# A change to a kernel

A Trainium2 kernel in Tile. Each change is traced through the code before it is run; then its result is given, and at the end why.

## The inputs

From the reference program:

~~~python
D_MODEL = 2048
BATCH = 1
SEQ = 256
DEPTH = 2
GRID_W = 64
A_HEAD_DIM = 128
A_WIDTH = D_MODEL // 2
A_HEADS = A_WIDTH // A_HEAD_DIM
HGRN_CHUNK = 64
B_WIDTH = D_MODEL // 2
B_GROUP_DIM = 128
B_GROUPS = B_WIDTH // B_GROUP_DIM
B_CHUNK = 128
IN0_COLS = 5 * A_WIDTH + 2 * B_WIDTH
MIX0_WIDTH = A_WIDTH + B_WIDTH
C_HEAD_DIM = 128
C_Q_HEADS = D_MODEL // C_HEAD_DIM
C_KV_HEADS = C_Q_HEADS // 4
C_GROUP = C_Q_HEADS // C_KV_HEADS
C_Q_BLOCK = 128
ROPE_THETA = 10000.0
IN1_COLS = (C_Q_HEADS + 2 * C_KV_HEADS) * C_HEAD_DIM
MIX1_WIDTH = C_Q_HEADS * C_HEAD_DIM
D_FF = 5632
CONV_W = 3
N_EVEN = (DEPTH + 1) // 2
N_ODD = DEPTH // 2
ALPHA = (2.0 * DEPTH) ** 0.25
BETA = (8.0 * DEPTH) ** -0.25
LN_EPS = 1e-5
RMS_EPS = 1e-6
kernel_name = 'hybrid_hgrn2_gmlp_axialgqa_convffn_deepnorm'
_drawn_inputs = setup_inputs
def setup_inputs(seed: int = 0) -> dict:
    key = jax.random.key(seed)
    ks = jax.random.split(key, 24)
    f32 = jnp.float32
    def nrm(k, shape, scale):
        return jax.random.normal(k, shape, f32) * scale
    return {
        'x': nrm(ks[0], (BATCH, SEQ, D_MODEL), 1.0),
        'w_in_ab': nrm(ks[1], (N_EVEN, D_MODEL, IN0_COLS), D_MODEL ** -0.5),
        'hgrn_lb_table': nrm(ks[2], (DEPTH + 1, A_WIDTH), 0.1),
        'hgrn_norm_g': 1.0 + nrm(ks[3], (N_EVEN, A_WIDTH), 0.02),
        'gmlp_ln_g': 1.0 + nrm(ks[4], (N_EVEN, B_WIDTH), 0.02),
        'gmlp_ln_b': nrm(ks[5], (N_EVEN, B_WIDTH), 0.02),
        'gmlp_ws': nrm(ks[6], (N_EVEN, B_GROUPS, B_CHUNK, B_CHUNK), B_CHUNK ** -0.5),
        'gmlp_bias': 1.0 + nrm(ks[7], (N_EVEN, B_GROUPS, B_CHUNK), 0.02),
        'w_out_ab': nrm(ks[8], (N_EVEN, MIX0_WIDTH, D_MODEL), BETA * MIX0_WIDTH ** -0.5),
        'w_in_attn': nrm(ks[9], (N_ODD, D_MODEL, IN1_COLS), D_MODEL ** -0.5),
        'q_norm_g': 1.0 + nrm(ks[10], (N_ODD, C_HEAD_DIM), 0.02),
        'k_norm_g': 1.0 + nrm(ks[11], (N_ODD, C_HEAD_DIM), 0.02),
        'w_out_attn': nrm(ks[12], (N_ODD, MIX1_WIDTH, D_MODEL), BETA * MIX1_WIDTH ** -0.5),
        'ffn_up': nrm(ks[13], (DEPTH, D_MODEL, 2 * D_FF), D_MODEL ** -0.5),
        'ffn_conv_w': nrm(ks[14], (DEPTH, CONV_W, 2 * D_FF), CONV_W ** -0.5),
        'ffn_conv_b': nrm(ks[15], (DEPTH, 2 * D_FF), 0.02),
        'ffn_down': nrm(ks[16], (DEPTH, D_FF, D_MODEL), BETA * D_FF ** -0.5),
        'ln1_g': 1.0 + nrm(ks[17], (DEPTH, D_MODEL), 0.02),
        'ln1_b': nrm(ks[18], (DEPTH, D_MODEL), 0.02),
        'ln2_g': 1.0 + nrm(ks[19], (DEPTH, D_MODEL), 0.02),
        'ln2_b': nrm(ks[20], (DEPTH, D_MODEL), 0.02),
    }
def setup_inputs(seed=0):
    import zlib
    import numpy as np
    out = dict(_drawn_inputs(seed))
    spreads = {}
    factors = {'hgrn_lb_table': 5.983,
     'hgrn_norm_g': 8.0,
     'gmlp_ln_g': 8.0,
     'gmlp_ln_b': 8.0,
     'gmlp_bias': 8.0,
     'q_norm_g': 8.0,
     'k_norm_g': 8.0,
     'ffn_conv_b': 6.744}
    for name, (base, spread) in spreads.items():
        noise = np.random.default_rng([zlib.crc32(name.encode()), seed]).standard_normal(out[name].shape)
        drawn = base * np.exp(spread * noise) if base else spread * noise
        out[name] = __import__('jax').numpy.asarray(drawn.astype(out[name].dtype))
    for name, factor in factors.items():
        out[name] = (out[name] * factor).astype(out[name].dtype)
    return out
~~~

## The kernel

This version passes the check below. Parts that the changes do not touch are left out, as marked.

~~~python
import math
from contextlib import ExitStack
import concourse.bass as bass
import concourse.tile as tile
from concourse import mybir
from concourse._compat import with_exitstack
F32 = mybir.dt.float32
F32R = mybir.dt.float32r
I32 = mybir.dt.int32
AF = mybir.ActivationFunctionType
ALU = mybir.AluOpType
AX = mybir.AxisListType
P = 128
T = 256
D = 2048
KT = D // P
DFF = 5632
NUP = DFF // 256
NH = 8
ALPHA = 4.0 ** 0.25
# ... lines 21 to 26 stand in the diff
def trunk_kernel(
    ctx: ExitStack,
    tc: tile.TileContext,
    x_tok: bass.AP,
    x_fm: bass.AP,
    w_in0: bass.AP,
    w_out0: bass.AP,
    w_in1: bass.AP,
    w_out1: bass.AP,
    w_up: bass.AP,
    w_down: bass.AP,
    conv: bass.AP,
    ln_rows: bass.AP,
    small: bass.AP,
    gm_rows: bass.AP,
    gm_bias: bass.AP,
    gm_ws: bass.AP,
    qk_rows: bass.AP,
    ident_d: bass.AP,
    masks_d: bass.AP,
    rope_d: bass.AP,
    out: bass.AP,
):
    nc = tc.nc
    PS = bass.MemoryType.PSUM
    cst = ctx.enter_context(tc.tile_pool(name="cst", bufs=1))
    wst = ctx.enter_context(tc.tile_pool(name="wst", bufs=4))
    whl = ctx.enter_context(tc.tile_pool(name="whl", bufs=4))
    tiny = ctx.enter_context(tc.tile_pool(name="tiny", bufs=2))
    psp = ctx.enter_context(tc.tile_pool(name="psp", bufs=8, space=PS))
    xh = cst.tile([P, KT, T], F32R, name="xh")
    xl = cst.tile([P, KT, T], F32R, name="xl")
    xt = cst.tile([P, 2, D], F32, name="xt")
    row_g = cst.tile([P, D], F32, name="row_g")
    row_b = cst.tile([P, D], F32, name="row_b")
    ident = cst.tile([P, P], F32, name="ident")
    stats = cst.tile([P, 2, 4, 6], F32, name="stats")
    ln_eps = cst.tile([P, 1], F32, name="ln_eps")
    rms_eps = cst.tile([P, 1], F32, name="rms_eps")
    cv = cst.tile([P, NUP, 2, 2, 4], F32, name="cv")
    def bank():
        return psp.tile([P, 512], F32, name="ps")
# ... lines 69 to 78 stand in the diff
    def mm3(o, ah, al, bh, bl, start, stop):
        nc.tensor.matmul(o, ah, bh, start=start, stop=False, skip_group_check=True)
        nc.tensor.matmul(o, ah, bl, start=False, stop=False, skip_group_check=True)
        nc.tensor.matmul(o, al, bh, start=False, stop=stop, skip_group_check=True)
# ... lines 83 to 94 stand in the diff
    def fm_block(w, act, nkb):
        ps = [bank(), bank()]
        for kb in range(nkb):
            h, l = wtile(w[kb])
            for j in range(2):
                k = 2 * kb + j
                ah, al = act(k)
                for c in range(4):
                    o = ps[c // 2][:, (c % 2) * T:(c % 2 + 1) * T]
# ... lines 104 to 135 stand in the diff
        shape = list(v.shape)
        t = tiny.tile(shape, F32, name="nt%d" % shape[-1])
        nc.scalar.activation(t, v, AF.Ln)
        nc.scalar.activation(r, t, AF.Exp, scale=-0.5)
        nc.vector.tensor_mul(t, r, r)
# ... lines 141 to 150 stand in the diff
        nb = tiny.tile([P, 1], F32, name="nb")
        nc.vector.bn_aggr(mv, stats[:, tt])
# ... lines 153 to 195 stand in the diff
            blocks = {}
            def evac(b, ps):
                c = ev.tile([P, 4, T], F32, name="c")
                for i in range(4):
                    h = ps[i // 2][:, (i % 2) * T:(i % 2 + 1) * T]
                    prm = cv[:, b, i // 2, i % 2]
                    nc.scalar.activation(c[:, i], h, AF.Identity, bias=prm[:, 3:4], scale=prm[:, 1:2])
                    nc.vector.scalar_tensor_tensor(c[:, i, 1:T], h[:, 0:T - 1], prm[:, 0:1], c[:, i, 1:T], ALU.mult, ALU.add)
                    nc.vector.scalar_tensor_tensor(c[:, i, 0:T - 1], h[:, 1:T], prm[:, 2:3], c[:, i, 0:T - 1], ALU.mult, ALU.add)
                nc.scalar.activation(c[:, 0:2], c[:, 0:2], AF.Silu)
                nc.gpsimd.tensor_mul(c[:, 0:2], c[:, 0:2], c[:, 2:4])
                ah = actp.tile([P, 2, T], F32R, name="ah")
                al = actp.tile([P, 2, T], F32R, name="al")
                split(ah, al, c[:, 0:2])
                blocks[b] = (ah, al)
# ... lines 211 to 229 stand in the diff
        mixp = st0.enter_context(tc.tile_pool(name="mixp", bufs=1))
        mh = mixp.tile([P, KT, T], F32R, name="mh")
        ml = mixp.tile([P, KT, T], F32R, name="ml")
        def m_act(k):
            return mh[:, k], ml[:, k]
        with ExitStack() as st1:
            gp = st1.enter_context(tc.tile_pool(name="gp", bufs=1))
            c0 = st1.enter_context(tc.tile_pool(name="c0", bufs=1))
            ones = c0.tile([P, P], F32, name="ones")
            msk = c0.tile([P, 2, P], I32, name="msk")
            sm0 = c0.tile([P, 2 * T], F32, name="sm0")
            sm1 = c0.tile([P, 2 * T], F32, name="sm1")
            cm = [sm0, sm1]
            sc0 = c0.tile([P, 2 * T], F32, name="sc0")
            sc1 = c0.tile([P, 2 * T], F32, name="sc1")
            sc = [sc0, sc1]
            smal = c0.tile([P, 32], F32, name="smal")
            lb = c0.tile([P, NH], F32, name="lb")
            oml = c0.tile([P, NH], F32, name="oml")
            gmw = c0.tile([P, NH, P], F32, name="gmw")
# ... lines 250 to 258 stand in the diff
                    nc.vector.memset(cm[d].rearrange("p (n c) -> p n c", c=64)[:, :, d * 63:d * 63 + 1], 0.0)
                    nc.vector.memset(sc[d], 0.0)
                tb = smal[:, 0:24].rearrange("p (j h) -> p j h", j=3)
                e3 = c0.tile([P, 3, NH], F32, name="e3")
                nc.vector.tensor_max(lb, tb[:, 0], tb[:, 1])
                nc.vector.tensor_max(lb, lb, tb[:, 2])
                for j in range(3):
                    nc.vector.tensor_sub(e3[:, j], tb[:, j], lb)
                nc.scalar.activation(e3, e3, AF.Exp)
                nc.vector.tensor_add(oml, e3[:, 0], e3[:, 1])
                nc.vector.tensor_add(oml, oml, e3[:, 2])
                nc.vector.reciprocal(oml, oml)
# ... lines 271 to 282 stand in the diff
                for tt in range(2):
                    nc.scalar.copy(t[:, tt], ps[tt])
                iv[c] = t
            def q_evac(p, ps):
                q = gp.tile([P, 512], F32, name="q", bufs=1)
                gs = gp.tile([P, 512], F32, name="gs", bufs=2)
                nc.scalar.copy(q, ps[0])
                nc.scalar.activation(gs, ps[1], AF.Sigmoid)
                for i in range(2):
                    cs = slice(i * T, i * T + T)
                    h = 2 * p + i
                    nc.vector.scalar_tensor_tensor(gs[:, cs], ps[1][:, cs], ng[:, h:h + 1], gs[:, cs], ALU.mult, ALU.mult)
                return q, gs
            def f_evac(p, ps, q):
                res = []
                for d in range(2):
# ... lines 299 to 304 stand in the diff
                    tcl = gp.tile([P, 512], F32, name="tcl", bufs=2)
                    td = gp.tile([P, 512], F32, name="td", bufs=2)
                    tk = gp.tile([P, 512], F32, name="tk", bufs=1)
                    dec = gp.tile([P, 8], F32, name="dec", bufs=4)
                    for i in range(2):
                        h = 2 * p + i
                        cs = slice(i * T, i * T + T)
                        nc.vector.tensor_scalar(ta[:, cs], ta[:, cs], oml[:, h:h + 1], lb[:, h:h + 1], ALU.mult, ALU.add)
                    nc.gpsimd.tensor_scalar(tk, ta, -1.0, 1.0, ALU.mult, ALU.add)
                    nc.scalar.activation(ta, ta, AF.Ln)
                    if d == 0:
                        nc.vector.tensor_tensor_scan(tb, cm[0], ta, 0.0, ALU.mult, ALU.add)
                    else:
                        def rev(a):
                            return bass.AP(a.tensor, a.offset + 511, [list(a.ap[0]), [-1, 512]])
                        nc.vector.tensor_tensor_scan(rev(tb[:, 0:512]), rev(cm[1][:, 0:512]), rev(ta[:, 0:512]), 0.0, ALU.mult, ALU.add)
# ... lines 321 to 323 left out
                    last = 63 if d == 0 else 0
                    b_mid = _ap(tb[:, mid:mid + 1], [64, 8], [0, 64])
                    b_last = _ap(tb[:, last:last + 1], [64, 8], [0, 64])
                    nc.vector.tensor_sub(v3(ta), v3(tb), b_mid)
                    nc.vector.tensor_sub(v3(tcl), v3(tb), b_last)
                    nc.scalar.activation(td, ta, AF.Exp)
                    nc.scalar.activation(ta, ta, AF.Exp, scale=-1.0)
                    nc.scalar.activation(tb, tb, AF.Exp)
                    nc.scalar.activation(tcl, tcl, AF.Exp, scale=-1.0)
                    nc.vector.tensor_copy(dec, v3(tb)[:, :, last])
                    nc.vector.tensor_mul(td, td, q)
                    nc.vector.tensor_mul(ta, ta, tk)
                    nc.gpsimd.tensor_mul(tcl, tcl, tk)
                    nc.gpsimd.tensor_mul(tb, tb, q)
                    res[d] = (td, ta, tb, tcl, dec)
                return res
# ... lines 340 to 345 stand in the diff
                    for i in range(2):
                        for tt in range(2):
                            cs = slice(i * T + tt * P, i * T + tt * P + P)
                            mm(ps[:, cs], ke[:, cs], qe[:, cs], start=(i == 0 and tt == 0), stop=True)
# ... lines 350 to 357 stand in the diff
                    for d in range(2):
                        for tt in range(2):
                            c = (2 * d + tt) * P
# ... lines 361 to 367 stand in the diff
                    for d, n in ((0, 0), (0, 2), (1, 2), (0, 1), (1, 3), (1, 1)):
                        r = slice((n % 2) * 64, (n % 2) * 64 + 64)
                        a = len([key for key in at if key[1] % 2 == n % 2])
                        o = pk[n % 2][:, a * P:a * P + P]
                        at[d, n] = o
                        mm(o, kd[r, 2 * d + n // 2], v[r, n // 2, hc[i]:hc[i] + P], start=(a == 0), stop=True)
                    for d in range(2):
                        order = (0, 1, 2) if d == 0 else (3, 2, 1)
                        nc.scalar.copy(S[:, d, 0], at[d, order[0]])
                        for a in (1, 2):
                            nn = i * 4 + order[a]
# ... lines 379 to 385 stand in the diff
                    for tt in range(2):
                        cs = slice(i * T + tt * P, i * T + tt * P + P)
                        for d in range(2):
                            mm(po[:, cs], v[:, tt, vs], sc[d][:, cs], start=(i == 0 and tt == 0 and d == 0), stop=False)
                    for d in range(2):
                        for a in range(3):
                            n = a + 1 if d == 0 else 2 - a
                            cs = slice(i * T + n * 64, i * T + n * 64 + 64)
                            mm(po[:, cs], states[i][:, d, a], res[d][2][:, cs], start=False, stop=(d == 1 and a == 2))
                yield
                sq = gp.tile([P, 512], F32, name="sq", bufs=1)
# ... lines 397 to 405 stand in the diff
                nc.vector.scalar_tensor_tensor(nw, pm, rms_eps, nw, ALU.add, ALU.mult)
                nc.vector.tensor_scalar(nw, nw, -0.5, 1.5, ALU.mult, ALU.add)
                nc.gpsimd.tensor_mul(r0, r0, gs)
                nc.vector.tensor_mul(sq, po, nw)
                nc.vector.tensor_mul(sq, sq, r0)
                split(mh[:, 2 * p:2 * p + 2], ml[:, 2 * p:2 * p + 2], sq.rearrange("p (h t) -> p h t", h=2))
            def v_evac(c, ps):
                v = row_b.rearrange("p (a c) -> p a c", a=2)
                for tt in range(2):
                    nc.scalar.copy(v[:, tt, c * 512:c * 512 + 512], ps[tt])
                    nc.vector.bn_stats(stats[:, tt, c], v[:, tt, c * 512:c * 512 + 512])
# ... lines 417 to 422 stand in the diff
                    rs = tiny.tile([P, 1], F32, name="rs")
                    nc.vector.bn_aggr(mv, stats[:, tt, 0:2])
                    nc.vector.tensor_scalar(ve, mv[:, 1:2], LN_EPS, None, ALU.add)
                    rstd_of(rs, ve)
                    for c in range(2):
                        cs = slice(c * 512, c * 512 + 512)
# ... lines 429 to 435 stand in the diff
                        g = 2 * a + i
                        for tt in range(2):
                            c = (2 * i + tt) * P
                            mm(ps[:, c:c + P], v[:, tt, g * P:g * P + P], gmw[:, g], start=(i == 0 and tt == 0), stop=True)
                    s = gp.tile([P, 512], F32, name="ta" if a < 2 else "tb", bufs=2)
                    nc.vector.tensor_add(s.rearrange("p (g a t) -> p g a t", g=2, a=2),
                                         ps.rearrange("p (g a t) -> p g a t", g=2, a=2),
                                         _ap(gmb[:, 2 * a, 0:1], [P, 2], [0, 2], [1, P]))
                    sts.append(s)
                    yield
            def u_evac(c, ps):
                for b in range(2):
                    s = sts[2 * c + b]
                    k = NH + 4 * c + 2 * b
                    nc.vector.tensor_mul(s, s, ps[b])
                    split(mh[:, k:k + 2], ml[:, k:k + 2], s.rearrange("p (h t) -> p h t", h=2))
            order = ["I0", "Q0", "F0", "Q1", "F1", "Q2", "I1", "F2", "Q3", "F3", "V0", "V1", "U0", "U1"]
# ... lines 453 to 464 stand in the diff
                    consts2()
                if kind == "I":
                    i_evac(i, ps)
                elif kind == "Q":
                    qg[i] = q_evac(i, ps)
                elif kind == "F":
                    side.append(hgrn(i, f_evac(i, ps, qg[i][0]), qg[i][1]))
                elif kind == "V":
                    v_evac(i, ps)
                    if i == 1:
                        side.append(gmlp())
                else:
# ... lines 477 to 489 stand in the diff
            rope = ap.tile([P, 2, 2, P], F32, name="rope")
            rq = ap.tile([P, 2, 2, P], F32, name="rq")
            rk = ap.tile([P, 2, 2, P], F32, name="rk")
            kh = ap.tile([P, 4, T], F32R, name="kh")
# ... lines 494 to 506 stand in the diff
                ss = tiny.tile([P, 4], F32, name="ss")
                rs = tiny.tile([P, 4], F32, name="rs4")
                pv = ps.rearrange("p (h d) -> p h d", h=4)
                nc.scalar.copy(q, pv)
                nc.scalar.activation(t1, pv, AF.Square)
                nc.vector.tensor_reduce(ss, t1, AX.X, ALU.add)
                nc.vector.tensor_scalar(ss, ss, 1.0 / P, RMS_EPS, ALU.mult, ALU.add)
                rstd_of(rs, ss)
                nc.vector.tensor_mul(q, q, _ap(rs[:, 0:1], [1, 4], [0, P]))
                nc.vector.tensor_mul(t1, q, _ap(tab[:, tt, 0, 0:1], [0, 4], [1, P]))
                for a in range(2):
                    nc.gpsimd.tensor_mul(_ap(t2[:, 0, 32 * a:32 * a + 1], [P, 4], [64, 2], [1, 32]),
# ... lines 519 to 524 stand in the diff
                ts = slice(tt * P, tt * P + P)
                split(oh[:, :, ts], ol[:, :, ts], pt.rearrange("p (h t) -> p h t", h=4))
# ... lines 527 to 538 stand in the diff
                        mm3(pp[:, tt * T:tt * T + T], qh[:, i, ts], ql[:, i, ts], kh[:, c], kl[:, c],
                            start=(tt == 0), stop=True)
                    mx = tiny.tile([P, 2], F32, name="mx")
                    sm = tiny.tile([P, 2], F32, name="sm")
                    nc.vector.tensor_reduce(mx, pp.rearrange("p (a s) -> p a s", a=2), AX.X, ALU.max)
                    nc.vector.tensor_scalar(mx, mx, -scale, None, ALU.mult)
                    pr = ap.tile([P, 2, T], F32, name="pr", bufs=2)
                    for tt in range(2):
                        nc.scalar.activation(pr[:, tt], pp[:, tt * T:tt * T + T], AF.Exp,
                                             bias=mx[:, tt:tt + 1], scale=scale, accum_out=sm[:, tt:tt + 1])
# ... lines 549 to 581 stand in the diff
    return np.ascontiguousarray(w.reshape(k // 256, 2, 128, n // 512, 512).transpose(3, 0, 2, 1, 4))
def _layout(np, i):
    g = {k: np.asarray(v) for k, v in i.items()}
    d = {}
    x = g["x"][0]
    d["x_tok"] = x.reshape(2, 128, 2048)
    d["x_fm"] = x.T.reshape(16, 128, 256).transpose(1, 0, 2)
# ... lines 589 to 591 left out
    for name in _ORDER0:
        kind, n = name[0], int(name[1])
        if kind in "IUV":
            o = off[kind.lower()] + 512 * n
            cols.append(w[:, o:o + 512])
        else:
            for part in ("q", "g") if kind == "Q" else ("fw", "bw"):
                o = off[part] + 256 * n
                cols.append(w[:, o:o + 256])
    d["w_in0"] = _blocks(np, np.concatenate(cols, axis=1))
    d["w_out0"] = _blocks(np, g["w_out_ab"][0])
    w = g["w_in_attn"][0]
    d["w_in1"] = _blocks(np, np.concatenate([w[:, 2048:2560], w[:, 2560:3072], w[:, :2048]], axis=1))
    d["w_out1"] = _blocks(np, g["w_out_attn"][0])
    d["w_up"] = np.stack([
        _blocks(np, u.reshape(2048, 2, 22, 256).transpose(0, 2, 1, 3).reshape(2048, 11264)) for u in g["ffn_up"]])
    d["w_down"] = np.stack([_blocks(np, u) for u in g["ffn_down"]])
    cw = np.concatenate([g["ffn_conv_w"], g["ffn_conv_b"][:, None]], axis=1)
    d["conv"] = cw.reshape(2, 4, 2, 22, 2, 128).transpose(0, 5, 3, 2, 4, 1)
    d["ln_rows"] = np.stack([g["ln1_g"], g["ln1_b"], g["ln2_g"], g["ln2_b"]], axis=1)
    d["small"] = np.concatenate([g["hgrn_lb_table"].reshape(24, 128), g["hgrn_norm_g"].reshape(8, 128)], axis=0).T
    d["gm_rows"] = np.concatenate([g["gmlp_ln_g"], g["gmlp_ln_b"]], axis=0)
    d["gm_bias"] = g["gmlp_bias"].reshape(1, 1024)
    d["gm_ws"] = g["gmlp_ws"][0].transpose(2, 0, 1)
# ... lines 616 to 618 left out
    d["qk_rows"] = np.concatenate([qg, swap(qg), kg, swap(kg)])[None]
    d["ident"] = np.eye(128, dtype=np.float32)
# ... lines 621 to 629 left out
    d["rope"] = np.stack([cos, sin], axis=1).reshape(2, 128, 2, 128).transpose(1, 0, 2, 3).astype(np.float32)
    return {k: np.ascontiguousarray(v) for k, v in d.items()}
_INS = ["x_tok", "x_fm", "w_in0", "w_out0", "w_in1", "w_out1", "w_up", "w_down", "conv", "ln_rows", "small",
        "gm_rows", "gm_bias", "gm_ws", "qk_rows", "ident", "masks", "rope"]
def _build(data):
    import concourse.bacc as _bacc
    nc = _bacc.Bacc("TRN2", target_bir_lowering=False, num_devices=1)
    arrays, args = {}, []
    for name in _INS:
        a = data[name]
# ... lines 640 to 646 stand in the diff
    import numpy as _np
    from concourse.bass_utils import run_bass_kernel_spmd as _run
    nc, arrays = _build(_layout(_np, inputs))
    r = _run(nc, [arrays], core_ids=[0])
    return r.results[0]["out_0_dram"].reshape(1, 256, 2048)
~~~

## The check

Each version is built for the chip and then run in the instruction-level simulator with its race detector on. The run must end, and the outputs must be finite and agree with the reference within bounds. A version can fail by a data race, a semaphore race, a deadlock, NaN or inf, wrong values, a read of memory that it has not written, or a refusal by the build. The simulator fills memory that was never written with NaN and refuses most reads of bytes that still belong to an earlier tile. Tile gives a tile its slot at its first write; tiles of one tag take their slots in the order in which the code first writes them, while other ready work may be reordered; a deadlock over slots is found when the kernel is built.

## Change 1, to the kernel above

~~~diff
--- before.py
+++ after.py
@@ -21,6 +21,7 @@
 LN_EPS = 1e-5
 RMS_EPS = 1e-6
 ACT_BUFS = 12
+HOLD = 4
 def _ap(ap, *dims):
     return bass.AP(ap.tensor, ap.offset, [list(ap.ap[0])] + [list(d) for d in dims])
 @with_exitstack
@@ -69,10 +70,10 @@
     def split(h, l, src):
         nc.scalar.copy(h, src)
         nc.vector.tensor_sub(l, src, h.bitcast(F32))
-    def wtile(src):
+    def wtile(src, pool=None):
         s = wst.tile([P, 2, 512], F32, name="s")
-        h = whl.tile([P, 2, 512], F32R, name="h")
-        l = whl.tile([P, 2, 512], F32R, name="l")
+        h = (pool or whl).tile([P, 2, 512], F32R, name="h")
+        l = (pool or whl).tile([P, 2, 512], F32R, name="l")
         nc.sync.dma_start(s, src)
         split(h, l, s)
         return h, l
@@ -83,12 +84,16 @@
     def mm(o, a, b, start, stop):
         nc.tensor.matmul(o, a, b, start=start, stop=stop, skip_group_check=True)
     side = []
+    nxt_id = [0]
     def tick():
         if side:
             try:
                 next(side[0])
             except StopIteration:
                 side.pop(0)
+    def wait(n):
+        for _ in range(n):
+            yield
     def flush():
         while side:
             tick()
@@ -104,32 +109,27 @@
                     cs = slice(c * P, c * P + P)
                     mm3(o, h[:, j, cs], l[:, j, cs], ah, al,
                         start=(k == 0 and c % 2 == 0), stop=(k == 2 * nkb - 1))
-            tick()
+                tick()
         return ps
-    def tm_block(w, act, kbs, hold=0, done=None):
-        ps = [bank(), bank()]
-        n = len(kbs)
-        def part(i, hl, tt):
+    class TmBlock:
+        def __init__(self, w, act, kbs):
+            self.w, self.act, self.kbs, self.ps = w, act, kbs, [bank(), bank()]
+        def part(self, i, hl, tt):
+            n, ts = len(self.kbs), slice(tt * P, tt * P + P)
             for j in range(2):
-                ah, al = act(2 * kbs[i] + j)
-                ts = slice(tt * P, tt * P + P)
-                mm3(ps[tt], ah[:, ts], al[:, ts], hl[0][:, j], hl[1][:, j],
+                ah, al = self.act(2 * self.kbs[i] + j)
+                mm3(self.ps[tt], ah[:, ts], al[:, ts], hl[0][:, j], hl[1][:, j],
                     start=(i == 0 and j == 0), stop=(i == n - 1 and j == 1))
-        for i in range(n - hold):
-            hl = wtile(w[kbs[i]])
-            part(i, hl, 0)
-            part(i, hl, 1)
-            tick()
-        if hold:
-            hls = [wtile(w[kbs[i]]) for i in range(n - hold, n)]
-            for tt in range(2):
-                for i, hl in zip(range(n - hold, n), hls):
-                    part(i, hl, tt)
-                done(ps[tt], tt)
-        elif done is not None:
-            done(ps[0], 0)
-            done(ps[1], 1)
-        return ps
+        def both(self, lo, hi):
+            for i in range(lo, hi):
+                hl = wtile(self.w[self.kbs[i]])
+                self.part(i, hl, 0)
+                tick()
+                self.part(i, hl, 1)
+                tick()
+            return self
+    def tm_block(w, act, kbs):
+        return TmBlock(w, act, kbs).both(0, len(kbs)).ps
     def x_act(k):
         return xh[:, k], xl[:, k]
     def rstd_of(r, v):
@@ -141,10 +141,12 @@
         nc.vector.tensor_mul(t, t, v)
         nc.vector.tensor_scalar(t, t, -0.5, 1.5, ALU.mult, ALU.add)
         nc.vector.tensor_mul(r, r, t)
+    def load(dst, src):
+        tc.keep_in_program_order(nc.sync.dma_start(dst, src))
     def load_rows(layer, which):
         for dst, i in ((row_g, 2 * which), (row_b, 2 * which + 1)):
-            nc.sync.dma_start(dst, ln_rows[layer, i].partition_broadcast(P))
-    def ln_half(tt, final):
+            load(dst, ln_rows[layer, i].partition_broadcast(P))
+    def ln_stat(tt):
         mv = tiny.tile([P, 2], F32, name="mv")
         ve = tiny.tile([P, 1], F32, name="ve")
         rs = tiny.tile([P, 1], F32, name="rs")
@@ -153,43 +155,95 @@
         nc.vector.tensor_scalar(ve, mv[:, 1:2], LN_EPS, None, ALU.add)
         rstd_of(rs, ve)
         nc.vector.scalar_tensor_tensor(nb, mv[:, 0:1], -1.0, rs, ALU.mult, ALU.mult)
-        for q in range(4):
-            cs = slice(q * 512, q * 512 + 512)
-            z = xt[:, tt, cs]
-            if q % 2 == 0:
-                nc.vector.scalar_tensor_tensor(z, z, mv[:, 0:1], row_g[:, cs], ALU.subtract, ALU.mult)
-                nc.vector.scalar_tensor_tensor(z, z, rs, row_b[:, cs], ALU.mult, ALU.add)
-            else:
-                nc.scalar.activation(z, z, AF.Identity, bias=nb, scale=rs)
-                nc.gpsimd.tensor_mul(z, z, row_g[:, cs])
-                nc.gpsimd.tensor_add(z, z, row_b[:, cs])
-            if final:
-                nc.sync.dma_start(out[tt, :, cs], z)
-                continue
-            pt = bank()
-            for i in range(4):
-                nc.tensor.transpose(pt[:, i * P:i * P + P], xt[:, tt, q * 512 + i * P:q * 512 + i * P + P], ident)
-            ts = slice(tt * P, tt * P + P)
-            pv = pt.rearrange("p (k t) -> p k t", k=4)
-            split(xh[:, 4 * q:4 * q + 4, ts], xl[:, 4 * q:4 * q + 4, ts], pv)
-    def resid(n, last, scaled=True, final=False):
-        def done(ps, tt):
-            z = xt[:, tt, n * 512:n * 512 + 512]
-            if scaled:
-                nc.vector.scalar_tensor_tensor(z, z, ALPHA, ps, ALU.mult, ALU.add)
-            else:
-                nc.vector.tensor_add(z, z, ps)
-            if last:
-                nc.vector.bn_stats(stats[:, tt, n], z)
-                if n == 3:
-                    ln_half(tt, final)
-        return done
-    def out_proj(w, act, korder, layer):
-        for n in range(4):
-            tm_block(w[n], act, korder, hold=4 if n == 3 else 0, done=resid(n, True))
-    def ffn(layer, final):
+        return mv, rs, nb
+    def ln_norm(tt, q, st, on_dve, final):
+        mv, rs, nb = st
+        cs = slice(q * 512, q * 512 + 512)
+        z = xt[:, tt, cs]
+        if on_dve:
+            nc.vector.scalar_tensor_tensor(z, z, mv[:, 0:1], row_g[:, cs], ALU.subtract, ALU.mult)
+            nc.vector.scalar_tensor_tensor(z, z, rs, row_b[:, cs], ALU.mult, ALU.add)
+        else:
+            nc.scalar.activation(z, z, AF.Identity, bias=nb, scale=rs)
+            nc.gpsimd.tensor_mul(z, z, row_g[:, cs])
+            nc.gpsimd.tensor_add(z, z, row_b[:, cs])
+        if final:
+            nc.sync.dma_start(out[tt, :, cs], z)
+    def ln_turn(tt, q):
+        pt = bank()
+        for i in range(4):
+            c = q * 512 + i * P
+            nc.tensor.transpose(pt[:, i * P:i * P + P], xt[:, tt, c:c + P], ident)
+        ts = slice(tt * P, tt * P + P)
+        split(xh[:, 4 * q:4 * q + 4, ts], xl[:, 4 * q:4 * q + 4, ts], pt.rearrange("p (k t) -> p k t", k=4))
+    def resid(ps, tt, n, last, scaled):
+        z = xt[:, tt, n * 512:n * 512 + 512]
+        if scaled:
+            nc.vector.scalar_tensor_tensor(z, z, ALPHA, ps, ALU.mult, ALU.add)
+        else:
+            nc.vector.tensor_add(z, z, ps)
+        if last:
+            nc.vector.bn_stats(stats[:, tt, n], z)
+    def ln_tables():
+        tc.keep_in_program_order(nc.scalar.preload_act_table_set("natural_log_exp_and_others"))
+    def boundary(w, act, kbs, n, scaled, nxt):
+        final = nxt is None
+        E = mybir.EngineType
+        with tc.tile_pool(name="hold%d" % nxt_id[0], bufs=HOLD) as hold:
+            nxt_id[0] += 1
+            blk = TmBlock(w, act, kbs)
+            m = len(kbs) - HOLD
+            blk.both(0, m)
+            ln_tables()
+            with tc.manual_schedule(engines={E.PE, E.DVE, E.Activation, E.Pool}):
+                hls = [wtile(w[kbs[m + i]], hold) for i in range(HOLD)]
+                for i in range(HOLD):
+                    blk.part(m + i, hls[i], 0)
+                if not final:
+                    nb = TmBlock(nxt, x_act, list(range(KT // 2)))
+                    nls = [wtile(nxt[i]) for i in range(HOLD)]
+                resid(blk.ps[0], 0, n, True, scaled)
+                st = ln_stat(0)
+                for q in (0, 1, 2, 3):
+                    ln_norm(0, q, st, q in (0, 3), final)
+                for i in range(HOLD):
+                    blk.part(m + i, hls[i], 1)
+                if not final:
+                    ln_turn(0, 0)
+                    nb.part(0, nls[0], 0)
+                    nb.part(1, nls[1], 0)
+                    ln_turn(0, 1)
+                resid(blk.ps[1], 1, n, True, scaled)
+                st = ln_stat(1)
+                for q in (0, 1, 2, 3):
+                    ln_norm(1, q, st, q in (0, 3), final)
+                if final:
+                    return None
+                nb.part(2, nls[2], 0)
+                nb.part(3, nls[3], 0)
+                ln_turn(1, 0)
+                nb.part(0, nls[0], 1)
+                nb.part(1, nls[1], 1)
+                ln_turn(1, 1)
+                nls += [wtile(nxt[i], hold) for i in (4, 5)]
+                nb.part(2, nls[2], 1)
+                for q in (2, 3):
+                    ln_turn(0, q)
+                    ln_turn(1, q)
+                nb.part(3, nls[3], 1)
+                for i in range(HOLD, KT // 2):
+                    hl = nls[i] if i < 6 else wtile(nxt[i], hold)
+                    nb.part(i, hl, 0)
+                    nb.part(i, hl, 1)
+            return nb.ps
+    def out_proj(w, act, nxt):
+        for n in range(3):
+            ps = tm_block(w[n], act, list(range(8)))
+            for tt in range(2):
+                resid(ps[tt], tt, n, True, True)
+        return boundary(w[3], act, list(range(8)), 3, True, nxt)
+    def ffn(layer, first, nxt):
         load_rows(layer, 1)
-        nc.sync.dma_start(cv, conv[layer])
         with ExitStack() as st:
             actp = st.enter_context(tc.tile_pool(name="actp%d" % layer, bufs=ACT_BUFS))
             ev = st.enter_context(tc.tile_pool(name="ev%d" % layer, bufs=2))
@@ -211,19 +265,39 @@
             def a_act(k):
                 ah, al = blocks[k // 2]
                 return ah[:, k % 2], al[:, k % 2]
+            def turn(ps):
+                us = []
+                for tt in range(2):
+                    u = ev.tile([P, 512], F32, name="u")
+                    nc.scalar.copy(u, ps[tt])
+                    us.append(u)
+                for _ in range(4):
+                    yield
+                pf = [bank(), bank()]
+                for c in range(4):
+                    for tt in range(2):
+                        o = (c % 2) * T + tt * P
+                        nc.tensor.transpose(pf[c // 2][:, o:o + P], us[tt][:, c * P:c * P + P], ident)
+                evac(0, pf)
             half = NUP // 2
             for ph in range(2):
                 for b in range(ph * half, ph * half + half):
-                    evac(b, fm_block(w_up[layer, b], x_act, KT // 2))
+                    if b == 0:
+                        side.append(turn(first))
+                    else:
+                        evac(b, fm_block(w_up[layer, b], x_act, KT // 2))
+                flush()
                 kbs = list(range(ph * half, ph * half + half))
                 for n in range(4):
-                    tm_block(w_down[layer, n], a_act, kbs, hold=4 if ph == 1 and n == 3 else 0,
-                             done=resid(n, ph == 1, scaled=(ph == 0), final=final))
-    for g in range(4):
-        s = wst.tile([P, 2, 512], F32, name="s")
-        sv = s.rearrange("p j c -> p (j c)").rearrange("p (k t) -> p k t", k=4)
-        nc.sync.dma_start(sv, x_fm[:, 4 * g:4 * g + 4])
-        split(xh[:, 4 * g:4 * g + 4], xl[:, 4 * g:4 * g + 4], sv)
+                    if ph == 1 and n == 3:
+                        return boundary(w_down[layer, n], a_act, kbs, n, False, nxt)
+                    ps = tm_block(w_down[layer, n], a_act, kbs)
+                    for tt in range(2):
+                        resid(ps[tt], tt, n, ph == 1, ph == 0)
+    def x_load(gp, kb):
+        s = gp.tile([P, 512], F32, name=("ta", "tb", "td")[kb % 3], bufs=2).rearrange("p (k t) -> p k t", k=2)
+        nc.sync.dma_start(s, x_fm[:, 2 * kb:2 * kb + 2])
+        split(xh[:, 2 * kb:2 * kb + 2], xl[:, 2 * kb:2 * kb + 2], s)
     nc.vector.memset(ln_eps, LN_EPS)
     nc.vector.memset(rms_eps, RMS_EPS)
     with ExitStack() as st0:
@@ -250,9 +324,9 @@
             gmb = c0.tile([P, NH, P], F32, name="gmb")
             ng = smal[:, 24:32]
             def consts():
-                nc.sync.dma_start(ident, ident_d)
-                nc.sync.dma_start(msk, masks_d)
-                nc.sync.dma_start(smal, small)
+                load(ident, ident_d)
+                load(msk, masks_d)
+                load(smal, small)
                 nc.vector.memset(ones, 1.0 / P)
                 for d in range(2):
                     nc.vector.memset(cm[d], 1.0)
@@ -271,12 +345,12 @@
                 nc.vector.tensor_mul(lb, e3[:, 0], oml)
                 nc.vector.tensor_scalar(oml, lb, -1.0, 1.0, ALU.mult, ALU.add)
             def consts2():
-                nc.sync.dma_start(gmw, gm_ws)
-                nc.sync.dma_start(gmb.rearrange("p g t -> p (g t)"), gm_bias[0].partition_broadcast(P))
-                nc.sync.dma_start(row_g[:, 0:1024], gm_rows[0].partition_broadcast(P))
-                nc.sync.dma_start(row_g[:, 1024:2048], gm_rows[1].partition_broadcast(P))
+                load(gmw, gm_ws)
+                load(gmb.rearrange("p g t -> p (g t)"), gm_bias[0].partition_broadcast(P))
+                load(row_g[:, 0:1024], gm_rows[0].partition_broadcast(P))
+                load(row_g[:, 1024:2048], gm_rows[1].partition_broadcast(P))
                 for tt in range(2):
-                    nc.sync.dma_start(xt[:, tt], x_tok[tt])
+                    load(xt[:, tt], x_tok[tt])
             iv = {}
             def i_evac(c, ps):
                 t = gp.tile([P, 2, 512], F32, name="iv", bufs=1)
@@ -299,6 +373,7 @@
                     ta = gp.tile([P, 512], F32, name="ta", bufs=2)
                     nc.scalar.activation(ta, ps[d], AF.Sigmoid)
                     res.append([ta])
+                ln_tables()
                 for d in range(2):
                     ta = res[d][0]
                     tb = gp.tile([P, 512], F32, name="tb", bufs=2)
@@ -340,6 +415,7 @@
             def hgrn(p, res, gs):
                 v = iv[p // 2]
                 hc = [(2 * p + i) % 4 * P for i in range(2)]
+                yield from wait(5)
                 for d in range(2):
                     qe, ke = res[d][0], res[d][1]
                     ps = bank()
@@ -350,8 +426,7 @@
                     mb = _ap(msk[:, d, 0:1], [0, 4], [1, P])
                     nc.vector.copy_predicated(sc[d].rearrange("p (a t) -> p a t", a=4), mb,
                                               ps.rearrange("p (a t) -> p a t", a=4))
-                    yield
-                po = None
+                    yield from wait(2)
                 states = []
                 for i in range(2):
                     pt = bank()
@@ -361,7 +436,7 @@
                             nc.tensor.transpose(pt[:, c:c + P], res[d][3][:, i * T + tt * P:i * T + tt * P + P], ident)
                     kd = gp.tile([P, 4, P], F32, name="kd", bufs=1)
                     nc.scalar.copy(kd.rearrange("p a t -> p (a t)"), pt)
-                    yield
+                    yield from wait(3)
                     S = gp.tile([P, 2, 3, P], F32, name="S", bufs=2)
                     pk = [bank(), bank()]
                     at = {}
@@ -379,7 +454,7 @@
                             nc.vector.scalar_tensor_tensor(S[:, d, a], S[:, d, a - 1], res[d][4][:, nn:nn + 1],
                                                            at[d, order[a]], ALU.mult, ALU.add)
                     states.append(S)
-                    yield
+                    yield from wait(3)
                 po = bank()
                 for i in range(2):
                     vs = slice(hc[i], hc[i] + P)
@@ -397,9 +472,11 @@
                 r0 = gp.tile([P, 512], F32, name="r0", bufs=1)
                 nw = gp.tile([P, 512], F32, name="nw", bufs=1)
                 nc.scalar.activation(sq, po, AF.Square)
+                yield from wait(3)
                 pm = bank()
                 mm(pm, ones, sq, start=True, stop=True)
                 yield
+                ln_tables()
                 nc.scalar.activation(nw, pm, AF.Ln, bias=rms_eps)
                 nc.scalar.activation(r0, nw, AF.Exp, scale=-0.5)
                 nc.vector.tensor_mul(nw, r0, r0)
@@ -417,6 +494,7 @@
             sts = []
             def gmlp():
                 v = row_b.rearrange("p (a c) -> p a c", a=2)
+                ln_tables()
                 for tt in range(2):
                     mv = tiny.tile([P, 2], F32, name="mv")
                     ve = tiny.tile([P, 1], F32, name="ve")
@@ -429,7 +507,7 @@
                         cb = slice(1024 + c * 512, 1024 + c * 512 + 512)
                         nc.vector.scalar_tensor_tensor(v[:, tt, cs], v[:, tt, cs], mv[:, 0:1], row_g[:, cs], ALU.subtract, ALU.mult)
                         nc.vector.scalar_tensor_tensor(v[:, tt, cs], v[:, tt, cs], rs, row_g[:, cb], ALU.mult, ALU.add)
-                yield
+                yield from wait(5)
                 for a in range(4):
                     ps = bank()
                     for i in range(2):
@@ -453,12 +531,18 @@
             qg = {}
             for n, name in enumerate(order):
                 kind, i = name[0], int(name[1])
-                if kind in "IV":
+                if n == 0:
+                    blk = TmBlock(w_in0[0], x_act, list(range(8)))
+                    for kb in range(8):
+                        x_load(gp, kb)
+                        blk.both(kb, kb + 1)
+                    ps = blk.ps
+                elif kind in "IV":
                     ps = tm_block(w_in0[n], x_act, list(range(8)))
                 else:
+                    ps = fm_block(w_in0[n], x_act, 8)
                     if name == "U0":
                         flush()
-                    ps = fm_block(w_in0[n], x_act, 8)
                 if n == 0:
                     consts()
                 if n == 1:
@@ -477,13 +561,17 @@
                     u_evac(i, ps)
             flush()
         load_rows(0, 0)
-        out_proj(w_out0, m_act, list(range(8)), 0)
-    ffn(0, False)
+        load(cv, conv[0])
+        up0 = out_proj(w_out0, m_act, w_up[0, 0])
+    in1 = ffn(0, up0, w_in1[0])
     with ExitStack() as st0:
         mixp = st0.enter_context(tc.tile_pool(name="mixq", bufs=1))
         mh1 = mixp.tile([P, KT, T], F32R, name="mh1")
         ml1 = mixp.tile([P, KT, T], F32R, name="ml1")
+        ready = set()
         def m1_act(k):
+            while k not in ready:
+                tick()
             return mh1[:, k], ml1[:, k]
         with ExitStack() as st1:
             ap = st1.enter_context(tc.tile_pool(name="ap", bufs=1))
@@ -494,13 +582,15 @@
             kl = ap.tile([P, 4, T], F32R, name="kl")
             vh = ap.tile([P, 2, 512], F32R, name="vh")
             vl = ap.tile([P, 2, 512], F32R, name="vl")
-            nc.sync.dma_start(rope, rope_d)
-            nc.sync.dma_start(row_g[:, 0:512], qk_rows[0].partition_broadcast(P))
+            load(rope, rope_d)
+            load(row_g[:, 0:512], qk_rows[0].partition_broadcast(P))
             for dst, o in ((rq, 0), (rk, 256)):
                 for c in range(2):
                     nc.vector.tensor_mul(dst[:, :, c], rope[:, :, c], _ap(row_g[:, o + c * P:o + c * P + 1], [0, 2], [1, P]))
             load_rows(1, 0)
-            def norm_rope(ps, tt, tab, oh, ol):
+            load(cv, conv[1])
+            ln_tables()
+            def norm_rope(ps, tt, tab):
                 q = ap.tile([P, 4, P], F32, name="qs", bufs=2)
                 t1 = ap.tile([P, 4, P], F32, name="t1", bufs=2)
                 t2 = ap.tile([P, 4, P], F32, name="t2", bufs=1)
@@ -519,6 +609,8 @@
                                          _ap(q[:, 0, 32 - 32 * a:33 - 32 * a], [P, 4], [64, 2], [1, 32]),
                                          _ap(tab[:, tt, 1, 32 * a:32 * a + 1], [0, 4], [64, 2], [1, 32]))
                 nc.vector.tensor_add(t1, t1, t2)
+                return t1
+            def rope_turn(t1, tt, oh, ol):
                 pt = bank()
                 for i in range(4):
                     nc.tensor.transpose(pt[:, i * P:i * P + P], t1[:, i], ident)
@@ -527,12 +619,15 @@
             def attention(c, ps):
                 qh = ap.tile([P, 4, T], F32R, name="qh", bufs=1)
                 ql = ap.tile([P, 4, T], F32R, name="ql", bufs=1)
+                ts = [norm_rope(ps[tt], tt, rq) for tt in range(2)]
+                yield from wait(4)
                 for tt in range(2):
-                    norm_rope(ps[tt], tt, rq, qh, ql)
-                yield
+                    rope_turn(ts[tt], tt, qh, ql)
+                    yield
                 scale = P ** -0.5
-                for i in range(4):
-                    hd = 4 * c + i
+                prs, ths = {}, {}
+                cs = slice(c * P, c * P + P)
+                def scores(i):
                     pp = bank()
                     for tt in range(2):
                         ts = slice(tt * P, tt * P + P)
@@ -549,33 +644,59 @@
                     nc.vector.reciprocal(sm, sm)
                     for tt in range(2):
                         nc.vector.tensor_scalar(pr[:, tt], pr[:, tt], sm[:, tt:tt + 1], None, ALU.mult)
-                    yield
+                    prs[i] = pr
+                def turn(i):
                     pt = bank()
                     for s in range(2):
                         for tt in range(2):
                             o = s * T + tt * P
-                            nc.tensor.transpose(pt[:, o:o + P], pr[:, tt, s * P:s * P + P], ident)
+                            nc.tensor.transpose(pt[:, o:o + P], prs[i][:, tt, s * P:s * P + P], ident)
                     th = ap.tile([P, 2, T], F32R, name="th", bufs=2)
                     tl = ap.tile([P, 2, T], F32R, name="tl", bufs=2)
                     split(th, tl, pt.rearrange("p (s t) -> p s t", s=2))
+                    ths[i] = th, tl
+                def values(i):
                     po = bank()
+                    th, tl = ths[i]
                     for s in range(2):
-                        cs = slice(c * P, c * P + P)
                         mm3(po[:, 0:T], vh[:, s, cs], vl[:, s, cs], th[:, s], tl[:, s], start=(s == 0), stop=(s == 1))
-                    split(mh1[:, hd], ml1[:, hd], po[:, 0:T])
+                    split(mh1[:, 4 * c + i], ml1[:, 4 * c + i], po[:, 0:T])
+                for a in range(6):
+                    if a < 4:
+                        scores(a)
+                    if 1 <= a < 5:
+                        turn(a - 1)
+                    if a >= 2:
+                        values(a - 2)
+                        ready.add(4 * c + a - 2)
+                    yield from wait(2)
+            def k_side(ps):
+                ts = [norm_rope(ps[tt], tt, rk) for tt in range(2)]
+                yield from wait(5)
+                for tt in range(2):
+                    rope_turn(ts[tt], tt, kh, kl)
                     yield
-            ps = tm_block(w_in1[0], x_act, list(range(8)))
-            for tt in range(2):
-                norm_rope(ps[tt], tt, rk, kh, kl)
+            side.append(k_side(in1))
             ps = tm_block(w_in1[1], x_act, list(range(8)))
             for tt in range(2):
                 split(vh[:, tt], vl[:, tt], ps[tt])
             for c in range(4):
                 ps = tm_block(w_in1[2 + c], x_act, list(range(8)))
                 side.append(attention(c, ps))
+            b0 = TmBlock(w_out1[0], m1_act, list(range(8)))
+            b1 = TmBlock(w_out1[1], m1_act, list(range(8)))
+            b0.both(0, 6)
+            b1.both(0, 6)
             flush()
-        out_proj(w_out1, m1_act, list(range(8)), 1)
-    ffn(1, True)
+            for n, blk in ((0, b0), (1, b1)):
+                blk.both(6, 8)
+                for tt in range(2):
+                    resid(blk.ps[tt], tt, n, True, True)
+        ps = tm_block(w_out1[2], m1_act, list(range(8)))
+        for tt in range(2):
+            resid(ps[tt], tt, 2, True, True)
+        up1 = boundary(w_out1[3], m1_act, list(range(8)), 3, True, w_up[1, 0])
+    ffn(1, up1, None)
 _ORDER0 = ["I0", "Q0", "F0", "Q1", "F1", "Q2", "I1", "F2", "Q3", "F3", "V0", "V1", "U0", "U1"]
 def _blocks(np, w):
     k, n = w.shape
@@ -640,7 +761,7 @@
         arrays[f"in_{name}_dram"] = a
         args.append(nc.dram_tensor(f"in_{name}_dram", a.shape, mybir.dt.from_np(a.dtype), kind="ExternalInput").ap())
     args.append(nc.dram_tensor("out_0_dram", (2, 128, 2048), F32, kind="ExternalOutput").ap())
-    with tile.TileContext(nc) as tc:
+    with tile.TileContext(nc, schedule_with_timeline_sim=True) as tc:
         trunk_kernel(tc, *args)
     return nc, arrays
 def kernel(**inputs):
~~~

### Trace

1. The hunks, in order.
   - `HOLD = 4`: a constant, used as the `bufs` of a new pool.
   - `wtile(src, pool=None)`: h/l tiles may come from another pool; `s` stays in `wst`.
   - `wait`, `nxt_id`: a generator of n yields and a counter.
   - `fm_block`: a tick per j, so 16 per block. `TmBlock` replaces `tm_block`'s body, also 16 ticks for 8 kbs.
   - `load`, `ln_tables`: pinned DMAs and table preloads.
   - `ln_half` is split into `ln_stat`, `ln_norm` and `ln_turn`; `resid` becomes direct; `boundary` adds pool `hold%d` and starts the next matmul block.
   - `ffn`: `turn` transposes the pre-computed up block 0 through a new tag `u` in `ev`; `cv` is loaded elsewhere.
   - `x_load`: x goes through `gp` tags ta/tb/td.
   - `hgrn`, `gmlp`, `attention`, `k_side`: more yields; attention is pipelined; `ready` gates `m1_act`.
   - `b0`/`b1` stay open across `flush()`; `schedule_with_timeline_sim=True`.

2. SBUF at the tightest point, the boundary inside `ffn`, in bytes per partition.
   - cst: xh, xl, xt 3·16384; row_g, row_b 2·8192; ident 512; stats 192; two eps 64; cv 22·2·2·4·4 = 1408. Sum 67712.
   - wst 4·4096 = 16384. whl, tags h and l, 8·4096 = 32768.
   - tiny has ten tags (nt1, nt4, mv, ve, rs, nb, ss, rs4, mx, sm), two each, padded to 32: 640. Base 117504.
   - actp 12·2·2048 = 49152. ev: c 2·4096 and u 2·2048 = 12288. hold 8·4096 = 32768.
   - Total 211712. The Trainium skill's SBUF page gives 224 KiB less 16 KiB, which is 212992. It fits with about 1,100 bytes left; thin, but it fits. The other boundaries hold only mixp/mixq (32768) beside hold.

3. Does each weight tile get a slot in `boundary`? `out_proj` has m = 8-4 = 4, the FFN m = 11-4 = 7. `hls` fills all four hold slots of h and l. `nls[0..3]` take whl, whose earlier users are `blk.both(0, m)`, ahead on PE. `nls += [wtile(nxt[i], hold) for i in (4, 5)]` needs hls[0] and hls[1] back; their last reads, `blk.part(m + i, hls[i], 1)`, precede on PE. Tiles 6 and 7 reuse hls[2] and hls[3]. No wait points forward.

4. Do the engines' fixed orders form a cycle? PE issues blk tt0, blk tt1, then `ln_turn(0, 0)`, which needs `ln_norm(0,0)` on DVE. DVE issues the weight splits, `resid(blk.ps[0]...)`, the norms, the split of `ln_turn(0,0)` and `(0,1)`, then `resid(blk.ps[1]...)`, which needs blk tt1, earlier on PE. The second half repeats this forward pattern. `wst` has four slots, each freed by a split that needs its DMA, a destination slot and its turn on ACT and DVE. No cycle.

5. Is xh read before its new value? `ln_turn(0,0)` writes k 0–3 for tt0, and parts 0 and 1 read exactly k 0–3. `ln_turn(0,1)` writes k 4–7, read by parts 2 and 3 of tt0. tt1 follows the same order. Quarters 2 and 3 are written for both tt before parts 4–7. Each nb bank sees i = 0..7 once, with start at i=0, j=0 and stop at i=7, j=1. Both nb banks are separate tiles, so one start clears nothing of the other.

6. Does `turn` give `evac` the right layout? `evac` reads `ps[i // 2][:, (i % 2) * T...]`, feature chunk i by time. `turn` writes chunk c, token half tt, to `pf[c // 2]` at `(c % 2) * T + tt * P`. These match. `first` came from `w_up[0, 0]` or `w_up[1, 0]`, the weight that `fm_block` would have used. `blocks[0]` is set by `flush()` at the latest, before `a_act`. Block 1 gives 16 ticks and `turn` needs five nexts. `cv` comes from `load(cv, conv[0])` before, and `load(cv, conv[1])` after FFN 0.

7. Does `hgrn(p)` end before its buffers are wanted again? Yields: 5 + 2·2 + 2·(3+3) + 1 + 3 + 1 = 26, so 27 nexts. F0 to F1 gives Q1 16 + F1 16 = 32. F1 to F2 gives 48, F2 to F3 32. ta, tb, td and tcl are therefore read before `f_evac(p+1)` rewrites them. `iv` has one buffer: `hgrn(1)` still reads iv[0], and Q2 plus I1 give 32 ticks before `i_evac(1)`. `hgrn(3)` has V0 and V1, 32 ticks. gs has two buffers, and Q1's comes while only gs(0) lives.

8. `flush()` moved after U0's `fm_block`. `u_evac` needs `sts`, which `gmlp` fills; the flush still precedes it. `gmlp` takes ta/tb after `hgrn(3)`. `load_rows(0, 0)` overwrites row_b after the last flush, so v has been read.

9. Attention needs 4 + 2 + 6·2 = 18 yields, 19 nexts, against 16 ticks per block, so a backlog grows. Trips:
   - c=1's block runs attention(0) through 16. c=2's finishes it with 3 and gives attention(1) 13.
   - c=3's finishes that with 6 and gives attention(2) 10.
   - b0 begins with attention(2) open and attention(3)'s ps unread.

   Banks then: b0 2, waiting ps 2, transient pp, pt and po 3, seven of eight. By b1, attention(3) has started within b0's 12 ticks (9 end attention(2)), so its ps is consumed: b0 2, b1 2, transient 3, again seven.

10. Does `m1_act` spin with nothing to tick? b0 and b1 before the flush use k 0–11, the heads of attention 0–2. Head 11 is added at next 17; b0's first four kbs bring attention(2) to 18. k 12–15 are read only after `flush()`. `ready.add` follows `values`, so mh1 is written first in code. pr and th have two buffers: `scores(a)` lives beside pr(a-1), and th(a-1) beside th(a-2). Two t1 tiles wait for `rope_turn` with `bufs=2`. `kh` is complete after k_side's 8 nexts, within the next block's 16 ticks.

11. `x_load(gp, kb)` fills k 2kb and 2kb+1 directly before `blk.both(kb, kb + 1)` reads them. The scratch is 2·256 floats, the 2048 bytes of ta/tb/td.

12. Table preloads name a set with both Ln and Exp, which the ScalarE page lists. Silu and Sigmoid still need another set; the same page says that a back-end pass loads what each activation needs. Operands: gpsimd touches only SBUF tiles, PSUM reads stay on ACT and DVE, and each DVE instruction has at most one PSUM tensor input. The exact effect of `keep_in_program_order` is not printed, but steps 3–10 show program order itself to be free of cycles.

13. No fault was found. The riskiest points are the roughly 1,100 spare bytes in the FFN boundary, closed by the limit of about 208 KiB, and the early `nb.part` reads of xh, closed by the `ln_turn` calls before each. The forecast is a pass, with the remaining doubt on space and on builder calls not shown.

Verdict before the run: it passes the check (chance of passing: 84 in 100).

### Result

The version passed the check.

## Why change 1 passed

A near version read memory that it had not written, or went out of bounds:

~~~text
RuntimeError: Attempt to read data for sbuf tensor mh1_12116 (id: 1472) accessed memory that's potentially conflicting with
  - ah_10772 (line 261, id: 1277)
~~~

From that version to this one:

~~~diff
--- before.py
+++ after.py
@@ -569,5 +569,8 @@
         mh1 = mixp.tile([P, KT, T], F32R, name="mh1")
         ml1 = mixp.tile([P, KT, T], F32R, name="ml1")
+        ready = set()
         def m1_act(k):
+            while k not in ready:
+                tick()
             return mh1[:, k], ml1[:, k]
         with ExitStack() as st1:
@@ -588,5 +591,5 @@
             load(cv, conv[1])
             ln_tables()
-            def norm_rope(ps, tt, tab, oh, ol):
+            def norm_rope(ps, tt, tab):
                 q = ap.tile([P, 4, P], F32, name="qs", bufs=2)
                 t1 = ap.tile([P, 4, P], F32, name="t1", bufs=2)
@@ -607,5 +610,6 @@
                                          _ap(tab[:, tt, 1, 32 * a:32 * a + 1], [0, 4], [64, 2], [1, 32]))
                 nc.vector.tensor_add(t1, t1, t2)
-                yield from wait(3)
+                return t1
+            def rope_turn(t1, tt, oh, ol):
                 pt = bank()
                 for i in range(4):
@@ -616,7 +620,9 @@
                 qh = ap.tile([P, 4, T], F32R, name="qh", bufs=1)
                 ql = ap.tile([P, 4, T], F32R, name="ql", bufs=1)
+                ts = [norm_rope(ps[tt], tt, rq) for tt in range(2)]
+                yield from wait(4)
                 for tt in range(2):
-                    yield from norm_rope(ps[tt], tt, rq, qh, ql)
-                yield from wait(2)
+                    rope_turn(ts[tt], tt, qh, ql)
+                    yield
                 scale = P ** -0.5
                 prs, ths = {}, {}
@@ -657,16 +663,18 @@
                     split(mh1[:, 4 * c + i], ml1[:, 4 * c + i], po[:, 0:T])
                 for a in range(6):
+                    if a < 4:
+                        scores(a)
+                    if 1 <= a < 5:
+                        turn(a - 1)
                     if a >= 2:
                         values(a - 2)
-                        yield
-                    if 1 <= a < 5:
-                        turn(a - 1)
-                        yield
-                    if a < 4:
-                        scores(a)
-                        yield
+                        ready.add(4 * c + a - 2)
+                    yield from wait(2)
             def k_side(ps):
+                ts = [norm_rope(ps[tt], tt, rk) for tt in range(2)]
+                yield from wait(5)
                 for tt in range(2):
-                    yield from norm_rope(ps[tt], tt, rk, kh, kl)
+                    rope_turn(ts[tt], tt, kh, kl)
+                    yield
             side.append(k_side(in1))
             ps = tm_block(w_in1[1], x_act, list(range(8)))
~~~

The place that could most easily break is `b0.both(0, 6)`: it reads `mh1` heads 0–11 while attention still runs as a side generator. Tile can order a read only after writes that the code issues earlier, so `values` must run before `m1_act` hands out the slice. That rule comes from the code and the message.

In the near version, attention has 6+2+12 = 20 yields, so 21 nexts; heads 0–3 of a group come at nexts 12, 15, 18 and 20. The three blocks after `attention(0)` is queued give 48 ticks. Attention 0 and 1 use 42, so heads 8–11 come at ticks 54, 57, 60 and 62. `b0`'s fifth trip reads k 8 and 9 after 56 ticks: head 9 is unwritten, and so are 10 and 11 at 58. The bytes still belonged to the FFN's `ah`, which is the pair the message names.

Now there are 4+2+12 = 18 yields, 19 nexts, and heads at nexts 11, 13, 15 and 17. Attention 0 and 1 use 38, so head 11 comes at tick 55, before 56. `while k not in ready:` with `tick()` holds the order whatever the pacing, as `ready.add(4 * c + a - 2)` follows `values(a - 2)`. By this count it never spins here. `flush()` covers heads 12–15.

On a chip. No chip run of this version is shown, and a pass in the simulator leaves that open.

The trace in hindsight. The forecast was right. Step 10 decided it: "Head 11 is added at next 17" and "b0's first four kbs bring attention(2) to 18" recount correctly (56 − 38 = 18), and `ready.add` follows `values`. Step 9's tick counts (3+13, 6+10, 9 more), step 7's 27 nexts and step 2's 211712 bytes also recount.

Step 13 ranked space and the early xh reads as riskiest; the near run shows that the mh1 read of step 10 was the fragile one. Step 12 leaned on unprinted behaviour of the table preloads and `keep_in_program_order`. The pass settles the doubts about space and those builder calls for the build and simulator only.

To carry over. When a consumer block is issued while a ticked generator still produces its input, count yields against ticks to the first read of each slice, and check that a gate forces the write to be issued before that read.
